# A change to a kernel

A Trainium2 kernel in Tile for eight cores. Each change is traced through the code before it is run; then its result is given, and at the end why.

## The inputs

From the reference program:

~~~python
D_MODEL = 1024
BATCH = 1
SEQ = 512
DEPTH = 1
N_BRANCH = 4
BRANCH_WIDTH = 512
EPS = 1e-6
Q_BLOCK = 128
GM_GROUPS = 4
GM_CHUNK = 128
GM_GROUP_DIM = BRANCH_WIDTH // GM_GROUPS
DSA_HEADS = 4
DSA_HEAD_DIM = BRANCH_WIDTH // DSA_HEADS
DSA_LATENT = 128
IDX_HEADS = 4
IDX_DIM = 64
TOPK_MAX = 256
CONV_WIDTH = 3
FOX_HEADS = 4
FOX_HEAD_DIM = BRANCH_WIDTH // FOX_HEADS
W = BRANCH_WIDTH
IN_SPLITS = (
    W, W, W,
    W, DSA_LATENT, IDX_HEADS * IDX_DIM, IDX_DIM, IDX_HEADS, W,
    W, W, W, W,
    W, W, W, FOX_HEADS, W,
    N_BRANCH * D_MODEL,
)
IN_WIDTH = sum(IN_SPLITS)
kernel_name = "hybrid_parallel_gated_mixers"
_drawn_inputs = setup_float32
def setup_float32(seed: int = 0) -> dict:
    key = jax.random.key(0)
    ks = jax.random.split(key, 16)
    f32 = jnp.float32
    nrm = lambda k, shp, sc: jax.random.normal(k, shp, f32) * sc
    return {
        'x': nrm(ks[0], (BATCH, SEQ, D_MODEL), 1.0),
        'norm_g': 1.0 + nrm(ks[1], (DEPTH, D_MODEL), 0.05),
        'w_in': nrm(ks[2], (DEPTH, D_MODEL, IN_WIDTH), D_MODEL ** -0.5),
        'gm_ln_g': 1.0 + nrm(ks[3], (DEPTH, W), 0.05),
        'gm_ln_b': nrm(ks[4], (DEPTH, W), 0.02),
        'gm_w_s': nrm(ks[5], (DEPTH, GM_GROUPS, GM_CHUNK, GM_CHUNK), GM_CHUNK ** -0.5),
        'gm_b_s': 1.0 + nrm(ks[6], (DEPTH, GM_GROUPS, GM_CHUNK), 0.1),
        'dsa_kv_g': 1.0 + nrm(ks[7], (DEPTH, DSA_LATENT), 0.05),
        'dsa_w_uk': nrm(ks[8], (DEPTH, DSA_HEADS, DSA_LATENT, DSA_HEAD_DIM), DSA_LATENT ** -0.5),
        'dsa_w_uv': nrm(ks[9], (DEPTH, DSA_HEADS, DSA_LATENT, DSA_HEAD_DIM), DSA_LATENT ** -0.5),
        'conv_w': nrm(ks[10], (DEPTH, CONV_WIDTH, W), CONV_WIDTH ** -0.5),
        'fox_b_f': jax.random.uniform(ks[11], (DEPTH, FOX_HEADS), f32, minval=1.0, maxval=4.0),
        'w_branch': nrm(ks[12], (DEPTH, N_BRANCH, W, D_MODEL), W ** -0.5),
        'w_out': nrm(ks[13], (DEPTH, D_MODEL, D_MODEL), 0.5 * D_MODEL ** -0.5),
        'final_g': 1.0 + nrm(ks[14], (D_MODEL,), 0.05),
    }
def setup_float32(seed=0):
    import zlib
    import numpy as np
    out = dict(_drawn_inputs(seed))
    spreads = {}
    factors = {'gm_ln_g': 8.0, 'gm_ln_b': 51.332, 'gm_b_s': 3.536, 'dsa_kv_g': 8.0, 'fox_b_f': 29.088}
    for name, (base, spread) in spreads.items():
        noise = np.random.default_rng([zlib.crc32(name.encode()), seed]).standard_normal(out[name].shape)
        drawn = base * np.exp(spread * noise) if base else spread * noise
        out[name] = __import__('jax').numpy.asarray(drawn.astype(out[name].dtype))
    for name, factor in factors.items():
        out[name] = (out[name] * factor).astype(out[name].dtype)
    return out
def setup_inputs():
    return {k: jnp.asarray(v).astype(jnp.bfloat16) for k, v in setup_float32(0).items()}
~~~

## The kernel

This version passes the check below. Parts that the changes do not touch are left out, as marked.

~~~python
from concourse import mybir
import concourse.bass as bass
import numpy as np
from concourse.libnrt import PhysicalAddress, get_dma_mask_from_physical, physical_to_logical_core_id
BF = mybir.dt.bfloat16
F32 = mybir.dt.float32
F32R = mybir.dt.float32r
I16 = mybir.dt.int16
AF = mybir.ActivationFunctionType
ALU = mybir.AluOpType
GROUPS = [list(range(8))]
BIG = 2.0 ** 100
SCALE = 128.0 ** -0.5
NB = 16
def input_shard_spec():
    g = ("core_b", "hbm")
    return {
        "x": (None, ("core_a", "core_b", "hbm"), None),
        "gm_w_s": (None, g, None, None),
        "gm_b_s": (None, g, None),
        "gm_ln_g": (None, g),
        "gm_ln_b": (None, g),
        "fox_b_f": (None, g),
    }
def _chip_cores(arm, node):
    cores = range(arm % 128 // 8 * 8, arm % 128 // 8 * 8 + 8)
    return {physical_to_logical_core_id(k, node) % 8: k for k in cores}
def _positions():
    i = np.arange(128)
    pos = np.zeros((8, 128, 3), np.float32)
    for r in range(8):
        pos[r, :, 0] = 64 * r + i % 64
        for qt in range(2):
            pos[r, :, 1 + qt] = 256 * qt + 64 * (i // 32) + 32 * (r // 4) + i % 32
    return pos
def kernel(tc, ins, outs):
# ... lines 37 to 39 left out
    win = ins["w_in"][0].rearrange("(k p) c -> p k c", p=128)
    v, s, t, g = nc.vector, nc.scalar, nc.tensor, nc.gpsimd
    E = mybir.EngineType
    with tc.sbuf_pool(name="sb", bufs=1) as pool, tc.psum_pool(name="ps", bufs=1) as pp, tc.manual_schedule(
        engines={E.PE, E.Activation, E.DVE, E.Pool, E.SP}
    ):
        def T(name, shape, dt=BF, tag=None, bufs=1):
            if tag is None:
                return pool.tile(shape, dt, name=name)
            return pool.tile(shape, dt, name=name, tag=tag, bufs=bufs)
        def F2(name, shape=(128, 512)):
            return T(name, list(shape), F32, "f2k", 8)
        def P(name, shape, dt, tag, bufs):
            return pp.tile(list(shape), dt, name=name, tag=tag, bufs=bufs)
        def pj(name, shape=(128, 512), dt=F32):
            return P(name, shape, dt, "pj", 3)
        def at(name, shape=(128, 512), dt=F32):
            return P(name, shape, dt, "at", 2)
        def sm(name, shape=(128, 512), dt=F32):
            return P(name, shape, dt, "sm", 1)
        def br(name, shape=(128, 512), dt=F32):
            return P(name, shape, dt, "br", 2)
        def gate(dst):
            g.memset(dst[(slice(0, 1),) * len(dst.shape)], 0.0)
        def load(dst, src):
            nc.sync.dma_start(out=dst, in_=src)
        x_hr = T("x_hr", [128, 512])
        load(x_hr[0:64, :], ins["x"][0][:, 0:512])
        nc.scalar.dma_start(out=x_hr[64:128, :], in_=ins["x"][0][:, 512:1024])
        warm = T("warm", [128, 512])
# ... lines 70 to 78 left out
        identb = T("identb", [128, 128])
# ... lines 80 to 89 left out
        pid = nc.sync.partition_id()
        h_i = pid % 4
# ... lines 92 to 95 left out
        load(pos[:], pos_d[bass.ds(pid, 1), :, :].rearrange("a p c -> (a p) c"))
        def wtile(name, n):
            return T(name, [128, 8, n])
        def wload(w, expr, n):
            load(w[:], win[:, :, bass.ds(expr, n)])
        w_dk = wtile("w_dk", 128)
# ... lines 102 to 112 left out
        cst = T("cst", [128, 8, 2, 66])
        g.memset(cst[:, 0, :, 0:2], 0.0)
        lsx = T("lsx", [128, 8], F32)
# ... lines 116 to 121 left out
        tri = trit[:]
# ... lines 123 to 128 left out
        zq_r = T("zq_r", [128, 8, 2, 64])
        c_r = T("c_r", [128, 8, 2, 66])
        g_r = T("g_r", [128, 8, 4, 64])
# ... lines 132 to 136 left out
        with tc.collective(replica_groups=GROUPS, shared_outs=shared, sems=10) as cc:
            def a2a(i, dst, src):
                cc.remote_dma_broadcast_einops(dst, src, remote_sem=cc.sems[i], rearrange="R p (S f) -> S p R f")
            def recv(i, tile):
                cc.wait_inc(cc.sems[i], 16, acquire=[tile[:]])
# ... lines 142 to 182 left out
            for hf in range(2):
                recv(hf, hall[hf])
            v.tensor_tensor(out=lo[:], in0=xg[:], in1=hi[:], op=ALU.subtract)
            w_dv = T("w_dv", [128, 8, 129])
            gate(w_dv[:])
            load(w_dv[:, :, 0:128], win[:, :, bass.ds(6084 + h_i * 128, 128)])
            load(w_dv[:, :, 128:129], win[:, :, bass.ds(6596 + h_i, 1)])
            def H(k):
                return hall[k // 4][:, k % 4].rearrange("p r f -> p (r f)")
            c_ps = br("c_ps", (64, 128))
            sp_p = at("sp_p", (64, 324))
            def mm_sp(x, o, c0, n, start, stop):
                for k in range(8):
                    t.matmul(o, lhsT=x[:, k, :], rhs=w_sp[k // 4][:, k % 4, c0:c0 + n], start=start and k == 0, stop=stop and k == 7)
            mm_sp(hi, c_ps[:], 0, 128, True, True)
            mm_sp(hi, sp_p[:, 256:324], 384, 68, True, False)
            mm_sp(lo, sp_p[:, 256:324], 384, 68, False, True)
            mm_sp(hi, sp_p[:, 0:256], 128, 256, True, False)
            mm_sp(lo, sp_p[:, 0:256], 128, 256, False, True)
            cj = T("cj", [64, 128])
            cs = T("cs", [64, 1], F32)
            s.activation(out=cj[:], in_=c_ps[:], func=AF.Square, scale=rstd[0:64, :], accum_out=cs[:])
            cms = T("cms", [64, 1], F32)
            g.tensor_scalar(out=cms[:], in0=cs[:], scalar1=1.0 / 128, scalar2=1e-6, op0=ALU.mult, op1=ALU.add)
            crs = T("crs", [64, 1], F32)
            g.tensor_tensor(out=crs[:], in0=cms[:], in1=mhalf[0:64, 0:1], op=ALU.pow)
            tin = T("tin", [64, 1280])
            kif = T("kif", [64, 64], F32)
            def q4(ap):
                return ap.rearrange("p (h f) -> p h f", h=4).unsqueeze(2).to_broadcast([64, 4, 2, 64])
            def q5(ap):
                return ap.rearrange("p (h d f) -> p h d f", h=4, d=2)
            cr2 = T("cr2", [64, 1], F32)
            v.tensor_tensor(out=cr2[:], in0=crs[:], in1=rstd[0:64, :], op=ALU.mult)
            v.scalar_tensor_tensor(out=tin[:, 0:128], in0=c_ps[:], scalar=cr2[:], in1=kvg[0:64, :], op0=ALU.mult, op1=ALU.mult)
            v.tensor_scalar(out=kif[:], in0=sp_p[:, 256:320], scalar1=rstd[0:64, :], scalar2=None, op0=ALU.mult)
            v.tensor_copy(out=tin[:, 128:192], in_=kif[:])
            v.tensor_tensor(out=tin[:, 192:256], in0=kif[:], in1=tin[:, 128:192], op=ALU.subtract)
            tt_p = sm("tt_p", (128, 10, 64), BF)
            for j in (0, 1):
                t.transpose(tt_p[:, j, :], tin[:, 128 * j:128 * j + 128], identb[0:64, 0:64])
            tsend = T("tsend", [128, 2, 64])
            v.tensor_copy(out=tsend[:], in_=tt_p[:, 0:2, :])
            cc.remote_dma_broadcast_einops(
                tall[:].rearrange("p x s -> p (x s)"), tsend[:].rearrange("p x f -> p (x f)"),
                remote_sem=cc.sems[2], repeat="R p (j f) -> S p (j R f)", sizes=dict(f=64))
            recv(2, tall)
            s.copy(out=q5(tin[:, 256:768]), in_=q4(sp_p[:, 0:256]))
            kd_p = pj("kd_p")
            def mm_kd(k0):
                for k in range(k0, k0 + 4):
                    t.matmul(kd_p[:], lhsT=w_dk[:, k, :], rhs=H(k), start=k == 0, stop=k == 7)
            mm_kd(0)
            kdT = T("kdT", [128, 512])
            w_av = wtile("w_av", 128)
            gate(w_av[:])
            wload(w_av, 512 + h_i * 128, 128)
            w_zq = wtile("w_zq", 256)
            wload(w_zq, 1024 + pid * 256 + p_i * 452 + ((pid // 2) % 2) * p_i * 3588, 256)
            w_dq = wtile("w_dq", 128)
            wload(w_dq, 5060 + h_i * 128, 128)
            bff = T("bff", [128, 1])
            load(bff[:], ins["fox_b_f"][0].partition_broadcast(128))
            w_au = wtile("w_au", 128)
            wload(w_au, h_i * 128, 128)
            w_g = [T("w_g%d" % i, [128, 8, 256]) for i in range(2)]
            for i in range(2):
                wload(w_g[i], 7112 + 256 * i + pid * 512, 256)
            gws = T("gws", [128, 128])
            load(gws[:], ins["gm_w_s"][0, 0])
            gbs = T("gbs", [1, 128])
            load(gbs[:], ins["gm_b_s"][0])
            lng = T("lng", [128, 128])
            load(lng[:], ins["gm_ln_g"][0].partition_broadcast(128))
            lnb = T("lnb", [128, 128])
            load(lnb[:], ins["gm_ln_b"][0].partition_broadcast(128))
            w_c = wtile("w_c", 256)
            wload(w_c, 3012 + pid * 256, 256)
            v.tensor_tensor(out=q5(tin[:, 768:1280]), in0=q4(sp_p[:, 0:256]), in1=q5(tin[:, 256:768]), op=ALU.subtract)
            for j in range(2, 10):
                t.transpose(tt_p[:, j, :], tin[:, 128 * j:128 * j + 128], identb[0:64, 0:64])
            qiT = T("qiT", [128, 8, 64])
            v.tensor_copy(out=qiT[:], in_=tt_p[:, 2:10, :])
            wsel = T("wsel", [128, 2], F32)
            for i in range(2):
                v.tensor_copy(out=wsel[64 * i:64 * i + 64, :], in_=sp_p[:, 320 + 2 * i:322 + 2 * i])
            wd = [T("wd%d" % i, [128, 128], F32) for i in range(2)]
            for i in range(2):
                v.tensor_scalar(out=wd[i][:], in0=i2, scalar1=wsel[:, i:i + 1], scalar2=None, op0=ALU.mult)
            c01 = T("c01", [128, 512])
            cneg = T("cneg", [128, 512])
            v.tensor_scalar(out=c01[:], in0=kidx[:], scalar1=pos[:, 0:1], scalar2=None, op0=ALU.is_le)
            v.tensor_scalar(out=cneg[:], in0=kidx[:], scalar1=pos[:, 0:1], scalar2=-32768.0, op0=ALU.is_gt, op1=ALU.mult)
            mm_kd(4)
            hp = T("hp", [128, 8, 8, 32])
            for i in range(2):
                v.tensor_copy(
                    out=hp[:, 4 * i:4 * i + 4],
                    in_=hall[i][:].rearrange("p k r (a f) -> p k r a f", a=2)[:, :, :, bass.ds(vp, 1), :].rearrange("p k r a f -> p k r (a f)"))
            def HP(k):
                return hp[:, k].rearrange("p r f -> p (r f)")
# ... lines 284 to 298 left out
            def mm_vd(kb):
                for k in range(8):
                    t.matmul(vd_p[kb // 2][:, kb % 2, :], lhsT=H(k)[:, 128 * kb:128 * kb + 128], rhs=w_dv[:, k, :], start=k == 0, stop=k == 7)
# ... lines 302 to 322 left out
            R = {}
            queues = {e: [] for e in ("PE", "ACT", "DVE", "POOL", "SP")}
            done = set()
            def op(eng, name, deps=()):
                def reg(fn):
                    queues[eng].append((name, tuple(deps), fn))
                    return fn
                return reg
            def flush():
                while any(queues.values()):
                    moved = False
                    for e in queues:
                        while queues[e] and all(d in done for d in queues[e][0][1]):
                            nm, _, fn = queues[e].pop(0)
                            fn()
                            done.add(nm)
                            moved = True
                    assert moved, {e: q[0][:2] for e, q in queues.items() if q}
# ... lines 341 to 347 left out
            ls, pre = lsx[:, 0:4], lsx[:, 4:8]
            wb = {n: T("wb%d" % n, [128, 4, 1024]) for n in range(4)}
            w_uk = T("w_uk", [128, 4, 128])
            w_uv = T("w_uv", [128, 4, 128])
            cw = T("cw", [128, 3, 4])
            cw12 = T("cw12", [12, 128])
            fg = T("fg", [128, 512])
            w_o = [T("w_o%d" % i, [128, 2, 1024]) for i in range(4)]
            wov = ins["w_out"][0].rearrange("(k p) c -> p k c", p=128)
            def wb_load(n):
                load(wb[n][:], ins["w_branch"][0, n].rearrange("(w p) d -> p w d", p=128))
            @op("SP", "ld1", ["gate1"])
            def _():
                load(w_uk[:], ins["dsa_w_uk"][0].rearrange("h l d -> l h d"))
                load(cw12[:], ins["conv_w"][0].rearrange("j (b p) -> (j b) p", p=128))
                wb_load(2)
            @op("SP", "ld2", ["gate2"])
            def _():
                wb_load(0)
                load(w_uv[:], ins["dsa_w_uv"][0].rearrange("h l d -> l h d"))
                wb_load(3)
            @op("SP", "ld3", ["gate3"])
            def _():
                wb_load(1)
            @op("SP", "ld3b", ["gate3b"])
            def _():
                for i in range(3):
                    load(w_o[i][:], wov[:, 2 * i:2 * i + 2, :])
            @op("SP", "ld4", ["gate4"])
            def _():
                for hf in range(2):
                    load(fg[64 * hf:64 * hf + 64, :], ins["final_g"][512 * hf:512 * hf + 512].partition_broadcast(64))
                load(w_o[3][:], wov[:, 6:8, :])
            def mm8(out_, lhs, rhs):
                for k in range(8):
                    t.matmul(out_, lhsT=lhs(k), rhs=rhs(k), start=k == 0, stop=k == 7)
            @op("PE", "va")
            def _():
                p = R["va"] = pj("va_p", (128, 4, 128))
                for c in range(4):
                    mm8(p[:, c, :], lambda k: H(k)[:, 128 * c:128 * c + 128], lambda k: w_av[:, k, :])
            def pe_proj(name, w, off):
                @op("PE", name)
                def _():
                    p = R[name] = pj(name + "_p")
                    mm8(p[:], lambda k: w[:, k, off:off + 128], H)
            def pe_half(name, w):
                @op("PE", name)
                def _():
                    p = R[name] = pj(name + "_p", (128, 256))
                    mm8(p[:], lambda k: w[:, k, :], HP)
# ... lines 399 to 403 left out
            def _():
                p = R["cum"] = sm("cum_p", (128, 4))
                t.matmul(p[:], lhsT=tri, rhs=ls, start=True, stop=False)
                t.matmul(p[:], lhsT=ones_f[:], rhs=pre, start=False, stop=True)
            pe_proj("g0", w_g[0], 0)
            @op("PE", "ck", ["cumb"])
            def _():
                p = R["ck"] = sm("ck_p")
                for kb in range(4):
                    t.matmul(p[:, 128 * kb:128 * kb + 128], lhsT=R["cumb"][:, kb, :], rhs=ident, start=True, stop=True)
            pe_proj("g1", w_g[0], 128)
            @op("PE", "ws", ["ld1"])
            def _():
                p = R["ws"] = br("wsT_p", (128, 128), BF)
                t.transpose(p[:], gws[:], identb[:])
                p = R["cwp"] = br("cw_p", (128, 12), BF)
                t.transpose(p[:], cw12[:], identb[0:12, 0:12])
            pe_proj("c0", w_c, 0)
            pe_proj("c1", w_c, 128)
            @op("PE", "lgd", ["qdT"])
            def _():
                R["lgd"] = []
                for qt in range(2):
                    nk = 256 * (qt + 1)
                    lg = (sm, br)[qt]("lgd%d" % qt, (128, nk))
                    t.matmul(lg[:], lhsT=R["qdT"][:, 128 * qt:128 * qt + 128], rhs=kdT[:, 0:nk], start=True, stop=True)
                    R["lgd"].append(lg)
            @op("PE", "uk", ["ld1"])
            def _():
                p = R["uk"] = pj("ukT_p", (128, 4, 128), BF)
                for i in range(4):
                    t.transpose(p[:, i, :], w_uk[:, i, :], identb[:])
            @op("PE", "cn")
            def _():
                p = R["cn"] = pj("cn_p", (128, 4, 128), BF)
                for i in range(4):
                    t.transpose(p[:, i, :], tall[:, 0, 128 * i:128 * i + 128], identb[:])
            pe_proj("g2", w_g[1], 0)
            @op("PE", "ql", ["ukT", "zq_send"])
            def _():
                p = R["ql"] = pj("ql_p", (128, 4, 64))
                for i in range(4):
                    t.matmul(p[:, i, :], lhsT=R["ukT"][:, i, :], rhs=zf[:, 4 + i, :], start=True, stop=True)
            @op("PE", "lgb", ["qlT"])
            def _():
                R["lgb"] = []
                for j in range(2):
                    lg = at("lgb%d" % j)
                    t.matmul(lg[:], lhsT=R["qlT"][:, 128 * j:128 * j + 128], rhs=tall[:, 0, :], start=True, stop=True)
                    R["lgb"].append(lg)
            pe_proj("g3", w_g[1], 128)
            def pe_pt(nm, nk):
                @op("PE", nm + "_pt", [nm + "_e", nm + "_dg"])
                def _():
                    p = R[nm + "_pt"] = pj(nm + "_pt", (128, nk // 128, 128))
                    for kb in range(nk // 128):
                        t.matmul(p[:, kb, :], lhsT=R[nm + "_e"][:, 128 * kb:128 * kb + 128], rhs=R[nm + "_dg"][:], start=True, stop=True)
            def pe_yd(qt):
                @op("PE", "yd%d" % qt, ["d%d_ptb" % qt])
                def _():
                    p = R["yd%d" % qt] = br("yd_p%d" % qt, (128, 128))
                    nb = 2 * (qt + 1)
                    for kb in range(nb):
                        t.matmul(p[:], lhsT=vd[:, kb, :], rhs=R["d%d_ptb" % qt][:, kb, :], start=kb == 0, stop=kb == nb - 1)
            def pe_ol(j):
                @op("PE", "ol%d" % j, ["b%d_ptb" % j])
                def _():
                    p = R["ol%d" % j] = at("ol_p%d" % j, (128, 128))
                    for kb in range(4):
                        t.matmul(p[:], lhsT=R["cnat"][:, kb, :], rhs=R["b%d_ptb" % j][:, kb, :], start=kb == 0, stop=kb == 3)
            def pe_branch(n, y):
                @op("PE", "br%d" % n, [y, "wb%d" % n])
                def _():
                    p = R["br%d" % n] = br("b_p%d" % n, (128, 8, 64))
                    for j in range(8):
                        for w in range(4):
                            t.matmul(p[:, j, :], lhsT=wb[n][:, w, 128 * j:128 * j + 128], rhs=R[y][:, w, :], start=w == 0, stop=w == 3)
# ... lines 481 to 487 left out
            def _():
                p = R["mix"] = br("mix_p", (128, 4, 64))
                t.matmul(p[:].rearrange("p c f -> p (c f)"), lhsT=ones_r[:], rhs=R["gbsp"][:].rearrange("p c r f -> p (c r f)"), start=True, stop=False)
                for c in range(4):
                    t.matmul(p[:, c, :], lhsT=R["vn"][:, c, :], rhs=R["wsTp"][:].rearrange("p r f -> p (r f)"), start=False, stop=c == 3)
# ... lines 493 to 495 left out
            def _():
                p = R["o"] = at("o_p", (128, 4, 64))
                for i in range(4):
                    t.matmul(p[:, i, :], lhsT=w_uv[:, i, :], rhs=R["ol"][:, 64 * i:64 * i + 64], start=True, stop=True)
# ... lines 500 to 504 left out
            def _():
                R["br1"] = [br("b_p1%d" % i, (128, 4, 64)) for i in range(2)]
                for j in range(8):
                    for w in range(4):
                        t.matmul(R["br1"][j // 4][:, j % 4, :], lhsT=wb[1][:, w, 128 * j:128 * j + 128], rhs=R["yb"][:, w, :], start=w == 0, stop=w == 3)
            def act_copy(name, dep, mk, src=None):
                @op("ACT", name, [dep])
                def _():
                    d = R[name] = mk()
                    s.copy(out=d[:], in_=(src or (lambda: R[dep][:]))())
            @op("ACT", "vas", ["va"])
            def _():
                s.copy(out=vas[:], in_=R["va"][:])
            @op("ACT", "fl", ["fa"])
            def _():
                fe = T("fe", [128, 4], F32)
                s.activation(out=fe[:], in_=R["fa"][:], func=AF.Exp)
                R["fl"] = T("fl", [128, 4], F32)
                s.activation(out=R["fl"][:], in_=fe[:], func=AF.Ln, bias=1.0)
            def act_z(b):
                @op("ACT", "zst%d" % b, ["z%d" % b])
                def _():
                    s.copy(out=zst[:, :, b, :], in_=R["z%d" % b][:].rearrange("p (r f) -> p r f", r=8))
            def act_g(b):
                @op("ACT", "gst%d" % b, ["g%d" % b])
                def _():
                    s.activation(out=gst[:, :, b, :], in_=R["g%d" % b][:].rearrange("p (r f) -> p r f", r=8), func=AF.Tanh, scale=0.5)
            def act_c(b):
                @op("ACT", "cst%d" % b, ["c%d" % b])
                def _():
                    cv = R["c%d" % b][:].rearrange("p (r f) -> p r f", r=8)
                    s.copy(out=cst[:, :, b, 2:66], in_=cv)
                    s.copy(out=cst[:, 1:8, b, 0:2], in_=cv[:, 0:7, 62:64])
# ... lines 538 to 544 left out
            def _():
                R["cks"] = F2("cks")
                s.mul(R["cks"][:], R["ck"][:], -1.0 / SCALE)
            act_g(1)
            @op("ACT", "vn0", ["nmr"])
            def _():
                R["vn0"] = F2("vn0", (128, 4, 128))
                for c in range(4):
                    s.activation(out=R["vn0"][:, c, :], in_=vas[:, c, :], func=AF.Identity, scale=R["ar"][:, c:c + 1], bias=R["nmr"][:, c:c + 1])
            act_c(0)
            @op("ACT", "zt", ["zq_send"])
            def _():
                z = R["zt"] = T("zt", [128, 16, 64])
                s.activation(out=z[:, 0:4, :], in_=zf[:, 0:4, :], func=AF.Tanh, scale=0.5)
                s.activation(out=z[:, 8:16, :], in_=zf[:, 8:16, :], func=AF.Tanh, scale=0.5)
# ... lines 560 to 562 left out
            def act_exp(nm, nk):
                @op("ACT", nm + "_e", [nm + "_lo"])
                def _():
                    e = R[nm + "_e"] = T(nm + "_e", [128, nk], BF, "ex", 3)
                    z = R[nm + "_z"] = T(nm + "_z", [128, 2], F32)
                    s.activation(out=e[:], in_=R[nm + "_lo"][:], func=AF.Exp, bias=R[nm + "_m"][:, 1:2], scale=SCALE, accum_out=z[:, 0:1])
# ... lines 569 to 573 left out
            def _():
                R["ct"] = T("ct", [128, 4, 64])
                s.activation(out=R["ct"][:], in_=cf[:, 12:16, 2:66], func=AF.Tanh, scale=0.5)
            def act_pt(nm, nk):
                act_copy(nm + "_ptb", nm + "_pt", lambda: T(nm + "_ptb", [128, nk // 128, 128]))
            def act_yd(qt):
                @op("ACT", "ydT%d" % qt, ["yd%d" % qt])
                def _():
                    if qt == 0:
                        R["ydT"] = T("ydT", [128, 256])
                    s.copy(out=R["ydT"][:, 128 * qt:128 * qt + 128], in_=R["yd%d" % qt][:])
            act_exp("b0", 512)
            act_exp("b1", 512)
            act_g(3)
            act_pt("d1", 512)
            act_pt("b0", 512)
            act_pt("b1", 512)
            act_yd(0)
            act_yd(1)
            @op("ACT", "ol", ["ol1"])
            def _():
                R["ol"] = T("ol", [128, 256])
                for j in range(2):
                    s.copy(out=R["ol"][:, 128 * j:128 * j + 128], in_=R["ol%d" % j][:])
            qj = T("qj", [128, 512], BF, tag="junk", bufs=1)
            cand = [T("cand%d" % n, [128, 1], F32) for n in range(NB)]
            sj = T("sj", [128, 18], F32)
            cur = [cand0]
            def topk(n):
                @op("DVE", "topk%d" % n)
                def _():
                    e = min(n + 3, 17)
                    v.tensor_scalar(out=qj[:], in0=qs[:], scalar1=cur[0][:], scalar2=None, op0=ALU.is_ge, op1=ALU.add, accum_out=cnts[:, 1 + n:2 + n])
                    v.scalar_tensor_tensor(out=sj[:, 0:e], in0=cnts[:, 0:e], scalar=128.0, in1=steps[:, 0:e], op0=ALU.is_ge, op1=ALU.mult, accum_out=cand[n][:])
                    cur[0] = cand[n]
# ... lines 609 to 611 left out
            def _():
                bffs = T("bffs", [128, 1], F32)
                v.tensor_copy(out=bffs[:], in_=bff[:])
                v.tensor_scalar(out=ff[:], in0=ff[:], scalar1=bffs[:], scalar2=None, op0=ALU.add)
                R["fa"] = T("fa", [128, 4], F32)
                v.scalar_tensor_tensor(out=R["fa"][:], in0=ff[:], scalar=-1.0, in1=ff[:], op0=ALU.mult, op1=ALU.min)
            topk(2)
            @op("DVE", "stats", ["vas"])
            def _():
                for c in range(4):
                    v.bn_stats(out=st[:, c, :], in_=vas[:, c, :])
# ... lines 623 to 625 left out
            def _():
                v.scalar_tensor_tensor(out=ls, in0=ff[:], scalar=0.0, in1=R["fl"][:], op0=ALU.min, op1=ALU.subtract)
                v.tensor_tensor_scan(out=pre[:, 1:4], data0=ls[:, 0:3], data1=ls[:, 0:3], initial=0.0, op0=ALU.add, op1=ALU.bypass)
# ... lines 629 to 632 left out
            def _():
                st4 = T("st4", [128, 4, 4, 6], F32)
                v.tensor_copy(out=st4[:].rearrange("p c r x -> p r c x"), in_=st_r[:, bass.ds(vp * 4, 4), :, :])
                mv = R["mv"] = T("mv", [128, 4, 2], F32)
                for c in range(4):
                    v.bn_aggr(out=mv[:, c, :], in_=st4[:, c, :, :].rearrange("p r x -> p (r x)"))
                R["av"] = T("av", [128, 4], F32)
                v.tensor_scalar(out=R["av"][:], in0=mv[:, :, 1], scalar1=1e-6, scalar2=None, op0=ALU.add)
# ... lines 641 to 644 left out
            def _():
                R["nmr"] = T("nmr", [128, 4], F32)
                v.scalar_tensor_tensor(out=R["nmr"][:], in0=R["mv"][:, :, 0], scalar=-1.0, in1=R["ar"][:], op0=ALU.mult, op1=ALU.mult)
            topk(11)
            topk(12)
            topk(13)
            topk(14)
            @op("DVE", "wsTp", ["ws"])
            def _():
                v.tensor_copy(out=cw[:].rearrange("p j b -> p (j b)"), in_=R["cwp"][:])
                wsT = T("wsT", [128, 128])
                v.tensor_tensor(out=wsT[:], in0=R["ws"][:], in1=tri, op=ALU.mult)
                R["wsTp"] = T("wsTp", [128, 2, 32])
                R["gbsp"] = T("gbsp", [1, 4, 2, 32])
                def part(src):
                    return src[:].rearrange("p (r a f) -> p r a f", r=2, a=2)[:, :, bass.ds(vp, 1), :].rearrange("p r a f -> p r (a f)")
                v.tensor_copy(out=R["gbsp"][:], in_=part(gbs).unsqueeze(1).to_broadcast([1, 4, 2, 32]))
                v.tensor_copy(out=R["wsTp"][:], in_=part(wsT))
            topk(15)
            eq = T("eq", [128, 512])
# ... lines 665 to 668 left out
            def _():
                thr = cur[0]
                v.tensor_scalar(out=eq[:], in0=qs[:], scalar1=thr[:], scalar2=-BIG, op0=ALU.is_equal, op1=ALU.mult)
                v.tensor_scalar(out=qj[:], in0=qs[:], scalar1=thr[:], scalar2=None, op0=ALU.is_gt, op1=ALU.add, accum_out=n1[:, 0:1])
                R["cumq"] = F2("cumq")
                v.tensor_tensor_scan(out=R["cumq"][:], data0=eq[:], data1=eq[:], initial=0.0, op0=ALU.add, op1=ALU.bypass)
                v.tensor_scalar(out=n1[:, 1:2], in0=n1[:, 0:1], scalar1=-128.0, scalar2=BIG, op0=ALU.add, op1=ALU.mult)
                v.tensor_scalar(out=lt[:], in0=qs[:], scalar1=thr[:], scalar2=-BIG, op0=ALU.is_lt, op1=ALU.mult)
                e2 = T("e2", [128, 512])
                v.scalar_tensor_tensor(out=e2[:], in0=R["cumq"][:], scalar=n1[:, 1:2], in1=eq[:], op0=ALU.is_lt, op1=ALU.mult)
                R["e2"] = e2
            def dve_lo(nm, lgk, idx, nk, bias):
                def fn():
                    lo_ = R[nm + "_lo"] = T(nm + "_lo", [128, nk], F32, "f2k", 8)
                    m = R[nm + "_m"] = T(nm + "_m", [128, 2], F32)
                    v.tensor_tensor_reduce(out=lo_[:], in0=R[lgk][idx][:], in1=bias(), scale=1.0, scalar=-3.0e38, op0=ALU.add, op1=ALU.max, accum_out=m[:, 0:1])
                    v.tensor_scalar(out=m[:, 1:2], in0=m[:, 0:1], scalar1=-SCALE, scalar2=None, op0=ALU.mult)
                return fn
# ... lines 687 to 689 left out
            def _():
                v.tensor_tensor(out=bb[:], in0=lt[:], in1=R["e2"][:], op=ALU.add)
            zs = T("zs", [128, 16, 64])
            @op("DVE", "zs", ["zt"])
            def _():
                zt = R["zt"]
                v.scalar_tensor_tensor(out=zs[:, 0:4, :], in0=zt[:, 0:4, :], scalar=1.0, in1=zf[:, 0:4, :], op0=ALU.add, op1=ALU.mult)
                v.scalar_tensor_tensor(out=zs[:, 8:16, :], in0=zt[:, 8:16, :], scalar=1.0, in1=zf[:, 8:16, :], op0=ALU.add, op1=ALU.mult)
            for j in range(2):
                op("DVE", "b%d_lo" % j, ["lgb"])(dve_lo("b%d" % j, "lgb", j, 512, lambda: bb[:]))
            def dve_dg(nm):
                @op("DVE", nm + "_dg", [nm + "_e"])
                def _():
                    z = R[nm + "_z"]
                    v.reciprocal(out=z[:, 1:2], in_=z[:, 0:1])
                    dg = R[nm + "_dg"] = T(nm + "_dg", [128, 128])
                    v.tensor_scalar(out=dg[:], in0=identb[:], scalar1=z[:, 1:2], scalar2=None, op0=ALU.mult)
            dve_dg("d0")
            @op("DVE", "d0_ptb", ["d0_pt"])
            def _():
                R["d0_ptb"] = T("d0_ptb", [128, 2, 128])
                v.tensor_copy(out=R["d0_ptb"][:], in_=R["d0_pt"][:])
            dve_dg("d1")
            dve_dg("b0")
            dve_dg("b1")
            @op("DVE", "yc", ["ct", "conv"])
            def _():
                czs = T("czs", [128, 4, 64])
                v.scalar_tensor_tensor(out=czs[:], in0=R["ct"][:], scalar=1.0, in1=cf[:, 12:16, 2:66], op0=ALU.add, op1=ALU.mult)
                v.tensor_tensor(out=czs[:], in0=czs[:], in1=cf[:, 0:4, 2:66], op=ALU.mult)
                R["yc"] = T("yc", [128, 4, 64])
                v.tensor_tensor(out=R["yc"][:], in0=czs[:], in1=R["conv"][:], op=ALU.mult)
            @op("DVE", "yaT", ["mix", "uaT"])
            def _():
                R["yaT"] = T("yaT", [128, 256])
                v.tensor_tensor(out=R["yaT"][:], in0=R["mix"][:].rearrange("p c f -> p (c f)"), in1=R["uaT"][:], op=ALU.mult)
            @op("DVE", "yb", ["o"])
            def _():
                R["yb"] = T("yb", [128, 4, 64])
                v.tensor_tensor(out=R["yb"][:], in0=R["o"][:], in1=zs[:, 8:12, :], op=ALU.mult)
            def dve_y(name, yr, z0, dep):
                @op("DVE", name, [dep])
                def _():
                    y = R[name] = T(name, [128, 4, 64])
                    v.tensor_tensor(
                        out=y[:].rearrange("q h (p f) -> q p h f", p=2), in0=yr[:].rearrange("q (p h) f -> q p h f", p=2),
                        in1=zs[:, z0:z0 + 4, :].rearrange("q h (p f) -> q p h f", p=2), op=ALU.mult)
            acc = [None]
            def dve_last():
                @op("DVE", "add1", ["br1", "g_send"])
                def _():
                    R["mT"] = []
                    for i in range(2):
                        o = F2("bl%d" % i, (128, 4, 64))
                        v.scalar_tensor_tensor(out=o[:], in0=gf[:, 1, 4 * i:4 * i + 4], scalar=1.0, in1=R["br1"][i][:], op0=ALU.add, op1=ALU.mult)
                        m = T("mT%d" % i, [128, 4, 64])
                        v.tensor_tensor(out=m[:], in0=acc[0][:, 4 * i:4 * i + 4], in1=o[:], op=ALU.add)
                        R["mT"].append(m)
            def dve_add(n, last=False):
                @op("DVE", "add%d" % n, ["br%d" % n, "g_send"])
                def _():
                    o = F2("bo%d" % n, (128, 8, 64))
                    v.scalar_tensor_tensor(out=o[:], in0=gf[:, n], scalar=1.0, in1=R["br%d" % n][:], op0=ALU.add, op1=ALU.mult)
                    if acc[0] is not None:
                        o2 = T("mT", [128, 8, 64]) if last else F2("ba%d" % n, (128, 8, 64))
                        v.tensor_tensor(out=o2[:], in0=acc[0][:], in1=o[:], op=ALU.add)
                        o = o2
                    acc[0] = o
            dve_y("ya", ya_r, 0, "ya_send")
            dve_y("yd", yd_r, 12, "yd_send")
            dve_add(2)
            dve_add(0)
            dve_add(3)
            dve_last()
            def send(name, i, tile, dst, src, dep, gated=None, a2=True):
                @op("POOL", name, dep)
                def _():
                    if a2:
                        a2a(i, dst, src())
                    else:
                        cc.remote_dma_broadcast_einops(dst, src(), remote_sem=cc.sems[i], repeat="R p f -> S p R f")
                    recv(i, tile)
                if gated:
                    @op("POOL", gated[0])
                    def _():
                        gate(gated[1][:])
            send("st_send", 6, st_r, st_r[:].rearrange("p r c x -> p r (c x)"), lambda: st[:].rearrange("p c x -> p (c x)"), ["stats"], ("gate1", w_uk), a2=False)
            send("zq_send", 3, zq_r, zq_r[:].rearrange("p r b f -> p r (b f)"), lambda: zst[:].rearrange("p s b f -> p (s b f)"), ["zst1"], ("gate2", wb[0]))
            @op("POOL", "ar", ["av"])
            def _():
                R["ar"] = T("ar", [128, 4], F32)
                g.tensor_tensor(out=R["ar"][:], in0=R["av"][:], in1=mhalf[:], op=ALU.pow)
            @op("POOL", "bd", ["cks"])
            def _():
                R["bd"] = []
                for qt in range(2):
                    b_ = F2("bd%d" % qt)
                    nk = 256 * (qt + 1)
                    g.tensor_tensor(out=b_[:, 0:nk], in0=R["cks"][:, 0:nk], in1=cmd[qt][:, 0:nk], op=ALU.add)
                    R["bd"].append(b_)
            @op("POOL", "gate3")
            def _():
                gate(wb[1][:])
            @op("POOL", "vn", ["vn0"])
            def _():
                R["vn"] = T("vn", [128, 4, 128])
                g.tensor_tensor(out=R["vn0"][:], in0=R["vn0"][:], in1=lng[:].unsqueeze(1).to_broadcast([128, 4, 128]), op=ALU.mult)
                g.tensor_tensor(out=R["vn"][:], in0=R["vn0"][:], in1=lnb[:].unsqueeze(1).to_broadcast([128, 4, 128]), op=ALU.add)
            send("c_send", 4, c_r, c_r[:].rearrange("p r b f -> p r (b f)"), lambda: cst[:].rearrange("p s b f -> p (s b f)"), ["cst1"], ("gate3b", w_o[0]))
            @op("POOL", "conv", ["wsTp"])
            def _():
                cy = T("cy", [128, 4, 66])
                g.tensor_tensor(out=cy[:], in0=cf[:, 4:8, :], in1=cf[:, 8:12, :], op=ALU.mult)
                ca = [T("ca%d" % j, [128, 4, 64], F32) for j in range(3)]
                for j in range(3):
                    g.tensor_tensor(out=ca[j][:], in0=cy[:, :, j:j + 64], in1=cw[:, j, :].unsqueeze(2).to_broadcast([128, 4, 64]), op=ALU.mult)
                g.tensor_tensor(out=ca[0][:], in0=ca[0][:], in1=ca[1][:], op=ALU.add)
                g.tensor_tensor(out=ca[0][:], in0=ca[0][:], in1=ca[2][:], op=ALU.add)
                R["conv"] = ca[0]
            send("g_send", 5, g_r, g_r[:].rearrange("p r b f -> p r (b f)"), lambda: gst[:].rearrange("p s b f -> p (s b f)"), ["gst3"])
            send("yd_send", 8, yd_r, yd_r[:], lambda: R["ydT"][:], ["ydT1"])
            send("ya_send", 7, ya_r, ya_r[:], lambda: R["yaT"][:], ["yaT"], ("gate4", fg))
            done.update(["wb%d" % n for n in range(4)])
            order = {
                "PE": "va z0 z1 qd ua cum g0 ck g1 ws uk cn lgd c0 ql lgb c1 g2 g3 d0_pt d1_pt b0_pt b1_pt yd0 yd1 mix ol0 ol1 br2 o br0 br3 br1",
                "ACT": "vas fl zst0 zst1 qdT uaT cumb gst0 cks gst1 ukT cnat vn0 d0_e cst0 qlT d1_e zt cst1 gst2 ct b0_e b1_e gst3 d1_ptb b0_ptb b1_ptb ydT0 ydT1 ol",
                "DVE": "topk0 topk1 fa topk2 stats topk3 topk4 lsx topk5 topk6 topk7 av topk8 topk9 topk10 nmr topk11 topk12 d0_lo topk13 wsTp d1_lo topk14 topk15 sel1 bb b0_lo b1_lo d0_dg d1_dg zs b0_dg b1_dg d0_ptb yc yaT yb ya yd add2 add0 add3 add1",
            }
            for e, names in order.items():
                by = {q[0]: q for q in queues[e]}
# ... lines 820 to 822 left out
            mT = R["mT"]
            f_o = [sm("f_o0", (128, 256)), br("f_o1", (128, 256))]
            for c in range(2):
                for k in range(8):
# ... lines 827 to 866 left out
~~~

## The check

Each version is built for the chip and then run in the instruction-level simulator with its race detector on. The run must end, and the outputs must be finite and agree with the reference within bounds. A version can fail by a data race, a semaphore race, a deadlock, NaN or inf, wrong values, a read of memory that it has not written, or a refusal by the build. The simulator fills memory that was never written with NaN and refuses most reads of bytes that still belong to an earlier tile. Tile gives a tile its slot at its first write; tiles of one tag take their slots in the order in which the code first writes them, while other ready work may be reordered; a deadlock over slots is found when the kernel is built. The race detector takes semaphore waits and drains, with what follows from them, as order. Queue order serves between TensorE's matmuls and transposes, except in the row-tile case below; on another engine it does not order a compute instruction's write after an earlier compute instruction's read, whatever the distance. It also counts as data races, when nothing orders them, two engines on one PSUM bank and 32-partition quadrant, reads included; two matmuls from different row tiles of one tiling mode into one bank and quadrant; and two Pool instructions in which different Q7 cores both read or both write the same 16 partitions, the cores being counted from each operand's start partition. A wait on an engine's compute instruction covers its earlier compute instructions. Most reads of SBUF or PSUM bytes last written under another tensor's name are refused, padding included.

## Change 1, to the kernel above

~~~diff
--- before.py
+++ after.py
@@ -183,10 +183,6 @@
             for hf in range(2):
                 recv(hf, hall[hf])
             v.tensor_tensor(out=lo[:], in0=xg[:], in1=hi[:], op=ALU.subtract)
-            w_dv = T("w_dv", [128, 8, 129])
-            gate(w_dv[:])
-            load(w_dv[:, :, 0:128], win[:, :, bass.ds(6084 + h_i * 128, 128)])
-            load(w_dv[:, :, 128:129], win[:, :, bass.ds(6596 + h_i, 1)])
             def H(k):
                 return hall[k // 4][:, k % 4].rearrange("p r f -> p (r f)")
             c_ps = br("c_ps", (64, 128))
@@ -195,9 +191,10 @@
                 for k in range(8):
                     t.matmul(o, lhsT=x[:, k, :], rhs=w_sp[k // 4][:, k % 4, c0:c0 + n], start=start and k == 0, stop=stop and k == 7)
             mm_sp(hi, c_ps[:], 0, 128, True, True)
-            mm_sp(hi, sp_p[:, 256:324], 384, 68, True, False)
+            t.matmul(sp_p[:], lhsT=warm[:, 0:64], rhs=warm[:, 0:324], start=True, stop=False)
+            mm_sp(hi, sp_p[:, 256:324], 384, 68, False, False)
+            mm_sp(hi, sp_p[:, 0:256], 128, 256, False, False)
             mm_sp(lo, sp_p[:, 256:324], 384, 68, False, True)
-            mm_sp(hi, sp_p[:, 0:256], 128, 256, True, False)
             mm_sp(lo, sp_p[:, 0:256], 128, 256, False, True)
             cj = T("cj", [64, 128])
             cs = T("cs", [64, 1], F32)
@@ -232,10 +229,12 @@
             def mm_kd(k0):
                 for k in range(k0, k0 + 4):
                     t.matmul(kd_p[:], lhsT=w_dk[:, k, :], rhs=H(k), start=k == 0, stop=k == 7)
-            mm_kd(0)
             kdT = T("kdT", [128, 512])
+            w_dv = T("w_dv", [128, 8, 129])
+            gate(w_dv[:])
+            load(w_dv[:, :, 0:128], win[:, :, bass.ds(6084 + h_i * 128, 128)])
+            load(w_dv[:, :, 128:129], win[:, :, bass.ds(6596 + h_i, 1)])
             w_av = wtile("w_av", 128)
-            gate(w_av[:])
             wload(w_av, 512 + h_i * 128, 128)
             w_zq = wtile("w_zq", 256)
             wload(w_zq, 1024 + pid * 256 + p_i * 452 + ((pid // 2) % 2) * p_i * 3588, 256)
@@ -243,11 +242,7 @@
             wload(w_dq, 5060 + h_i * 128, 128)
             bff = T("bff", [128, 1])
             load(bff[:], ins["fox_b_f"][0].partition_broadcast(128))
-            w_au = wtile("w_au", 128)
-            wload(w_au, h_i * 128, 128)
             w_g = [T("w_g%d" % i, [128, 8, 256]) for i in range(2)]
-            for i in range(2):
-                wload(w_g[i], 7112 + 256 * i + pid * 512, 256)
             gws = T("gws", [128, 128])
             load(gws[:], ins["gm_w_s"][0, 0])
             gbs = T("gbs", [1, 128])
@@ -257,10 +252,16 @@
             lnb = T("lnb", [128, 128])
             load(lnb[:], ins["gm_ln_b"][0].partition_broadcast(128))
             w_c = wtile("w_c", 256)
+            wload(w_g[0], 7112 + pid * 512, 256)
             wload(w_c, 3012 + pid * 256, 256)
+            wload(w_g[1], 7368 + pid * 512, 256)
+            w_au = wtile("w_au", 128)
+            wload(w_au, h_i * 128, 128)
             v.tensor_tensor(out=q5(tin[:, 768:1280]), in0=q4(sp_p[:, 0:256]), in1=q5(tin[:, 256:768]), op=ALU.subtract)
             for j in range(2, 10):
                 t.transpose(tt_p[:, j, :], tin[:, 128 * j:128 * j + 128], identb[0:64, 0:64])
+            mm_kd(0)
+            mm_kd(4)
             qiT = T("qiT", [128, 8, 64])
             v.tensor_copy(out=qiT[:], in_=tt_p[:, 2:10, :])
             wsel = T("wsel", [128, 2], F32)
@@ -273,7 +274,6 @@
             cneg = T("cneg", [128, 512])
             v.tensor_scalar(out=c01[:], in0=kidx[:], scalar1=pos[:, 0:1], scalar2=None, op0=ALU.is_le)
             v.tensor_scalar(out=cneg[:], in0=kidx[:], scalar1=pos[:, 0:1], scalar2=-32768.0, op0=ALU.is_gt, op1=ALU.mult)
-            mm_kd(4)
             hp = T("hp", [128, 8, 8, 32])
             for i in range(2):
                 v.tensor_copy(
@@ -355,29 +355,29 @@
             w_o = [T("w_o%d" % i, [128, 2, 1024]) for i in range(4)]
             wov = ins["w_out"][0].rearrange("(k p) c -> p k c", p=128)
             def wb_load(n):
-                load(wb[n][:], ins["w_branch"][0, n].rearrange("(w p) d -> p w d", p=128))
+                for i in range(2):
+                    load(wb[n][:, 2 * i:2 * i + 2, :], ins["w_branch"][0, n].rearrange("(w p) d -> p w d", p=128)[:, 2 * i:2 * i + 2, :])
             @op("SP", "ld1", ["gate1"])
             def _():
                 load(w_uk[:], ins["dsa_w_uk"][0].rearrange("h l d -> l h d"))
                 load(cw12[:], ins["conv_w"][0].rearrange("j (b p) -> (j b) p", p=128))
+                wb_load(3)
+            @op("SP", "ld2", ["gate2"])
+            def _():
                 wb_load(2)
-            @op("SP", "ld2", ["gate2"])
-            def _():
+                load(w_uv[:], ins["dsa_w_uv"][0].rearrange("h l d -> l h d"))
                 wb_load(0)
-                load(w_uv[:], ins["dsa_w_uv"][0].rearrange("h l d -> l h d"))
-                wb_load(3)
             @op("SP", "ld3", ["gate3"])
             def _():
                 wb_load(1)
             @op("SP", "ld3b", ["gate3b"])
             def _():
-                for i in range(3):
+                for i in range(4):
                     load(w_o[i][:], wov[:, 2 * i:2 * i + 2, :])
             @op("SP", "ld4", ["gate4"])
             def _():
                 for hf in range(2):
                     load(fg[64 * hf:64 * hf + 64, :], ins["final_g"][512 * hf:512 * hf + 512].partition_broadcast(64))
-                load(w_o[3][:], wov[:, 6:8, :])
             def mm8(out_, lhs, rhs):
                 for k in range(8):
                     t.matmul(out_, lhsT=lhs(k), rhs=rhs(k), start=k == 0, stop=k == 7)
@@ -587,7 +587,6 @@
             act_g(3)
             act_pt("d1", 512)
             act_pt("b0", 512)
-            act_pt("b1", 512)
             act_yd(0)
             act_yd(1)
             @op("ACT", "ol", ["ol1"])
@@ -712,6 +711,10 @@
             dve_dg("d1")
             dve_dg("b0")
             dve_dg("b1")
+            @op("DVE", "b1_ptb", ["b1_pt"])
+            def _():
+                R["b1_ptb"] = T("b1_ptb", [128, 4, 128])
+                v.tensor_copy(out=R["b1_ptb"][:], in_=R["b1_pt"][:])
             @op("DVE", "yc", ["ct", "conv"])
             def _():
                 czs = T("czs", [128, 4, 64])
@@ -757,9 +760,9 @@
                     acc[0] = o
             dve_y("ya", ya_r, 0, "ya_send")
             dve_y("yd", yd_r, 12, "yd_send")
+            dve_add(3)
             dve_add(2)
             dve_add(0)
-            dve_add(3)
             dve_last()
             def send(name, i, tile, dst, src, dep, gated=None, a2=True):
                 @op("POOL", name, dep)
@@ -774,7 +777,7 @@
                     def _():
                         gate(gated[1][:])
             send("st_send", 6, st_r, st_r[:].rearrange("p r c x -> p r (c x)"), lambda: st[:].rearrange("p c x -> p (c x)"), ["stats"], ("gate1", w_uk), a2=False)
-            send("zq_send", 3, zq_r, zq_r[:].rearrange("p r b f -> p r (b f)"), lambda: zst[:].rearrange("p s b f -> p (s b f)"), ["zst1"], ("gate2", wb[0]))
+            send("zq_send", 3, zq_r, zq_r[:].rearrange("p r b f -> p r (b f)"), lambda: zst[:].rearrange("p s b f -> p (s b f)"), ["zst1"], ("gate2", wb[2]))
             @op("POOL", "ar", ["av"])
             def _():
                 R["ar"] = T("ar", [128, 4], F32)
@@ -787,15 +790,12 @@
                     nk = 256 * (qt + 1)
                     g.tensor_tensor(out=b_[:, 0:nk], in0=R["cks"][:, 0:nk], in1=cmd[qt][:, 0:nk], op=ALU.add)
                     R["bd"].append(b_)
-            @op("POOL", "gate3")
-            def _():
-                gate(wb[1][:])
             @op("POOL", "vn", ["vn0"])
             def _():
                 R["vn"] = T("vn", [128, 4, 128])
                 g.tensor_tensor(out=R["vn0"][:], in0=R["vn0"][:], in1=lng[:].unsqueeze(1).to_broadcast([128, 4, 128]), op=ALU.mult)
                 g.tensor_tensor(out=R["vn"][:], in0=R["vn0"][:], in1=lnb[:].unsqueeze(1).to_broadcast([128, 4, 128]), op=ALU.add)
-            send("c_send", 4, c_r, c_r[:].rearrange("p r b f -> p r (b f)"), lambda: cst[:].rearrange("p s b f -> p (s b f)"), ["cst1"], ("gate3b", w_o[0]))
+            send("c_send", 4, c_r, c_r[:].rearrange("p r b f -> p r (b f)"), lambda: cst[:].rearrange("p s b f -> p (s b f)"), ["cst1"], ("gate3", wb[1]))
             @op("POOL", "conv", ["wsTp"])
             def _():
                 cy = T("cy", [128, 4, 66])
@@ -806,14 +806,15 @@
                 g.tensor_tensor(out=ca[0][:], in0=ca[0][:], in1=ca[1][:], op=ALU.add)
                 g.tensor_tensor(out=ca[0][:], in0=ca[0][:], in1=ca[2][:], op=ALU.add)
                 R["conv"] = ca[0]
-            send("g_send", 5, g_r, g_r[:].rearrange("p r b f -> p r (b f)"), lambda: gst[:].rearrange("p s b f -> p (s b f)"), ["gst3"])
+            send("g_send", 5, g_r, g_r[:].rearrange("p r b f -> p r (b f)"), lambda: gst[:].rearrange("p s b f -> p (s b f)"), ["gst3"], ("gate3b", w_o[0]))
             send("yd_send", 8, yd_r, yd_r[:], lambda: R["ydT"][:], ["ydT1"])
             send("ya_send", 7, ya_r, ya_r[:], lambda: R["yaT"][:], ["yaT"], ("gate4", fg))
             done.update(["wb%d" % n for n in range(4)])
             order = {
-                "PE": "va z0 z1 qd ua cum g0 ck g1 ws uk cn lgd c0 ql lgb c1 g2 g3 d0_pt d1_pt b0_pt b1_pt yd0 yd1 mix ol0 ol1 br2 o br0 br3 br1",
-                "ACT": "vas fl zst0 zst1 qdT uaT cumb gst0 cks gst1 ukT cnat vn0 d0_e cst0 qlT d1_e zt cst1 gst2 ct b0_e b1_e gst3 d1_ptb b0_ptb b1_ptb ydT0 ydT1 ol",
-                "DVE": "topk0 topk1 fa topk2 stats topk3 topk4 lsx topk5 topk6 topk7 av topk8 topk9 topk10 nmr topk11 topk12 d0_lo topk13 wsTp d1_lo topk14 topk15 sel1 bb b0_lo b1_lo d0_dg d1_dg zs b0_dg b1_dg d0_ptb yc yaT yb ya yd add2 add0 add3 add1",
+                "PE": "va z0 cum z1 ck qd ws lgd g0 c0 c1 d0_pt d1_pt uk cn ql lgb yd0 yd1 g1 g2 g3 ua b0_pt b1_pt mix ol0 ol1 br3 o br2 br0 br1",
+                "ACT": "fl vas zst0 cumb zst1 cks qdT gst0 cst0 cst1 d0_e d1_e ukT cnat qlT vn0 d1_ptb zt ydT0 ydT1 gst1 gst2 ct b0_e b1_e gst3 uaT b0_ptb ol",
+                "DVE": "topk0 fa topk1 topk2 lsx topk3 topk4 stats topk5 topk6 topk7 d0_lo topk8 d1_lo av topk9 d0_dg d1_dg topk10 nmr topk11 d0_ptb topk12 topk13 wsTp topk14 topk15 sel1 bb b0_lo b1_lo zs b0_dg b1_dg b1_ptb yd yc yaT add3 yb ya add2 add0 add1",
+                "POOL": "st_send gate1 bd zq_send gate2 ar c_send gate3 yd_send vn conv g_send gate3b ya_send gate4",
             }
             for e, names in order.items():
                 by = {q[0]: q for q in queues[e]}
~~~

### Trace

1. The diff, hunk by hunk.
 - `w_dv`, its gate and its two loads move from after `recv(hf, hall[hf])` to after `recv(2, tall)`.
 - The `sp_p` group (tag `at`, 64 x 324 fp32) now opens with a `warm` x `warm` matmul, start=True; the four `mm_sp` calls follow with start=False.
 - `mm_kd(0)` and `mm_kd(4)` (tag `pj`) move behind the transposes j = 2..9. `gate(w_av[:])` goes.
 - The loads of `w_au`, `w_g` and `w_c` are reordered.
 - `wb_load` is split in two halves; ld1 to ld4 carry other weights.
 - `b1_ptb` moves from ACT to DVE.
 - `dve_add(3)` is registered first.
 - gate2 now touches `wb[2]`; gate3 belongs to `c_send`, gate3b to `g_send`.
 - `order` is rewritten for PE, ACT and DVE, and a POOL line is added. This touches the slots of PSUM tags `pj` (3), `at` (2), `sm` (1), `br` (2).

2. `sp_p` group. 324 fp32 are 1296 bytes, inside one 2 KiB bank. The opening matmul covers columns 0..323 and partitions 0..63, so every written-bit of those columns is set and the later matmuls add. By the Trainium skill's PSUM page, start clears the whole bank's bits in the written quadrants; only one start now runs there, so neither column range loses its bits. The result is right if `warm` holds zeros. The write of `warm` is in lines left out; the value cannot be confirmed there. bf16 operands and an fp32 output are legal.

3. Moved loads. `w_g[0]` at 7112 + pid*512 and `w_g[1]` at 7368 + pid*512: 7112 + 256 = 7368, the same columns as before. For pid = 7 the last column is 7368 + 3584 + 255 = 11207, and IN_WIDTH is 1536 + 1476 + 2048 + 2052 + 4096 = 11208, in bounds. `w_av` loses its gate but still sits behind the `w_dv` load on the SP queue; the gate only delayed it, and the load writes all of `w_av`.

4. `mm_kd`. `kd_p` gets its slot at its first matmul. Between the old and new places no other printed line writes a `pj` tile. k = 0..3 then 4..7, start at 0, stop at 7: unchanged sum.

5. Weights under the gates. `wb_load(n)` writes [0:2] and [2:4], four blocks together. ld1 loads `wb[3]`, ld2 `wb[2]` and `wb[0]`, ld3 `wb[1]`, ld3b all four `w_o`. Each gate writes one element of a tile whose load follows: `w_uk`, `wb[2]`, `wb[1]`, `w_o[0]`, `fg`. All tiles are still loaded once.

6. Are the `order` names complete? PE: 33 names before and after. ACT: 30 before, 29 after (`b1_ptb` left). DVE gains exactly `b1_ptb`. POOL lists 15 names; the registered ones are five-plus gates and sends: st_send, gate1, zq_send, gate2, ar, bd, vn, c_send, gate3, conv, g_send, gate3b, yd_send, ya_send, gate4, also 15. The top-k chain stays in ascending n. `acc` starts with add3 and is read by add2, add0, add1 in that order. These close.

7. `pj`, three slots. The new PE sequence is va z0 z1 qd g0 c0 c1 d0_pt d1_pt uk cn ql g1 ... (taking the hidden projections as `pj`). When `ql` is written, d1_pt is unread, because ACT runs `... ukT cnat qlT vn0 d1_ptb`. Must `ql` wait for `d1_ptb`, which sits behind `qlT`? Slots come from a free pool: `cn`, written before `ql`, can take uk's slot once `ukT` has read it, and `cnat`, which frees cn's slot, stands ahead of `qlT` on ACT. So `ql` need not take d1_pt's slot. Strict rotation would make a cycle here, but free-pool allocation does not require one.

8. `br`, two slots. The PE order now begins `va z0 cum z1 ck qd ws lgd`. The op `ws` writes two `br` tiles:
 `p = R["ws"] = br("wsT_p", (128, 128), BF)` and `p = R["cwp"] = br("cw_p", (128, 12), BF)`.
 With `return P(name, shape, dt, "br", 2)` these two fill the tag. The next PE op, `lgd`, loops qt = 0, 1 with `lg = (sm, br)[qt]("lgd%d" % qt, (128, nk))`. For qt = 0 the tile is `sm`; for qt = 1 it is `br` with nk = 512, a third `br` tile. Its first matmul needs one of `wsT_p` and `cw_p` to be released.

9. Who releases them? `cw_p` is read by `in_=R["cwp"][:]` and `wsT_p` by `in0=R["ws"][:]`, both inside the DVE op `wsTp`. No other printed line reads either. So lgd1 waits for `wsTp`, whichever free slot is chosen.

10. Where does `wsTp` stand on DVE? New order: `topk7 d0_lo topk8 d1_lo av topk9 d0_dg d1_dg topk10 nmr topk11 d0_ptb topk12 topk13 wsTp`. `d1_lo` is ahead of it. `dve_lo` reads `R[lgk][idx][:]`; the lines that register d0_lo and d1_lo are left out, but the other tile `lgd` makes is lgd1, and the 512-wide d1 chain (`act_pt("d1", 512)`) can only come from the nk = 512 tile. Also ahead of `wsTp` is `d1_dg`, which depends on `d1_e`, which depends on `d1_lo`.

11. Does that form a cycle? lgd1's matmul waits for a `br` slot; the slot waits for `wsTp`; `wsTp` is behind `d1_lo` in DVE's in-order queue; `d1_lo` reads what lgd1's matmul writes. The cycle is closed. Test against the old order: PE `ws uk cn lgd`, DVE `d0_lo topk13 wsTp d1_lo`. There `wsTp` precedes `d1_lo`; `d0_lo` needs only the `sm` tile, so `wsTp` runs and frees both slots. The old order escapes exactly where the new one does not.

12. Could something break the cycle? `flush` asserts only over named deps, where `lgd` needs `qdT` and `wsTp` needs `ws`; it emits everything without modelling slots, so its assertion does not fire. The queues are under `tc.manual_schedule` with DVE listed, so the printed order is meant to hold. Earlier `br` tiles such as `c_ps` being released adds nothing: the tag has two slots in all, both held.

13. Remaining places. `b1_ptb` on DVE copies PSUM into a bf16 SBUF tile, legal, and comes after b1_dg, which b1_pt needs. POOL puts `yd_send` before `vn`; ydT1 on ACT follows vn0 and needs no `vn`, so nothing loops there.

14. Weighing. The `warm` value is unseen and the `pj` question closes under free-pool allocation. The `br` cycle of steps 8 to 11 rests on the printed orders, holds on every schedule, and is met at build time, before any value is computed. The forecast is a deadlock over the `br` slots between `ws`, `lgd` and `wsTp`.

Verdict before the run: it deadlocks (chance of passing: 3 in 100).

### Result

The version deadlocked.

~~~text
concourse.bass_interp.DeadlockException: Deadlock detected!
Tile lgd1_606 (needed by I-607, InstMatmult from kernel.py::429) is waiting for a slot of tag 'br' of pool 'ps' (bufs=2); all of that tag's slots are held by cw_p_586, wsT_p_584.
If the tiles on a line above must be live at the same time, raise bufs= for their tag or give some of them another tag.
Core 0, ins I-609, InstMatmult from kernel.py::383 deadlocked waiting for instruction I-607, InstMatmult from kernel.py::429 to start in instruction I-609
Core 0, ins I-610, InstMatmult from kernel.py::383 deadlocked waiting for instruction I-609, InstMatmult from kernel.py::383 to start in instruction I-610
Core 0, ins I-611, InstMatmult from kernel.py::383 deadlocked waiting for instruction I-610, InstMatmult from kernel.py::383 to start in instruction I-611
Core 0, ins I-618, InstMatmult from kernel.py::383 deadlocked waiting for instruction I-609, InstMatmult from kernels/tile_own_a
~~~

## Trying a fix

Steps 8 to 11 found it: the message's lgd1_606 waits at I-607 for a `br` slot (bufs=2), held by cw_p_586 and wsT_p_584; the message is cut. The repair puts `wsTp` ahead of `d1_lo` on DVE, which keeps the new PE order and two slots.

~~~diff
--- before.py
+++ after.py
@@ -814,5 +814,5 @@
                 "PE": "va z0 cum z1 ck qd ws lgd g0 c0 c1 d0_pt d1_pt uk cn ql lgb yd0 yd1 g1 g2 g3 ua b0_pt b1_pt mix ol0 ol1 br3 o br2 br0 br1",
                 "ACT": "fl vas zst0 cumb zst1 cks qdT gst0 cst0 cst1 d0_e d1_e ukT cnat qlT vn0 d1_ptb zt ydT0 ydT1 gst1 gst2 ct b0_e b1_e gst3 uaT b0_ptb ol",
-                "DVE": "topk0 fa topk1 topk2 lsx topk3 topk4 stats topk5 topk6 topk7 d0_lo topk8 d1_lo av topk9 d0_dg d1_dg topk10 nmr topk11 d0_ptb topk12 topk13 wsTp topk14 topk15 sel1 bb b0_lo b1_lo zs b0_dg b1_dg b1_ptb yd yc yaT add3 yb ya add2 add0 add1",
+                "DVE": "topk0 fa topk1 topk2 lsx topk3 topk4 stats topk5 topk6 topk7 d0_lo topk8 wsTp d1_lo av topk9 d0_dg d1_dg topk10 nmr topk11 d0_ptb topk12 topk13 topk14 topk15 sel1 bb b0_lo b1_lo zs b0_dg b1_dg b1_ptb yd yc yaT add3 yb ya add2 add0 add1",
                 "POOL": "st_send gate1 bd zq_send gate2 ar c_send gate3 yd_send vn conv g_send gate3b ya_send gate4",
             }
~~~

`wsTp` needs `ws`, whose chain through `ld1`, `gate1` and `stats` lies earlier on every queue, and `d0_lo` needs only the `sm` tile. Both `br` slots are then freed before `d1_lo`, and `yd0` and `yd1` follow its release. No tile is added. The risks left are a hidden `f2k` wait, the three `pj` slots around `ql` and the unseen value of `warm`; they weigh less than the closed cycle. Chance of passing: 81 in 100.

The patched version stopped with an error in the simulator.

~~~text
concourse.bass_interp.WorkerFailure: Worker process crashed during simulation: 1 (exit code 1), 2 (exit code 1), 3 (exit code 1), 4 (exit code 1), 5 (exit code 1), 6 (exit code 1), 7 (exit code 1), 8 (exit code 1)
Worker 1 raised RuntimeError: I-269: start=False matmul into sp_p_235 outside an open accumulation group in that PSUM bank (none started, already stopped, or the data belongs to another group): missing start=True?
(The other workers' errors are in this exception's `raised`, and on stderr.)
~~~

### A second try, on top of the first

The `br` deadlock of the first try is gone; a fault that it hid now shows. Worker 1 reports I-269, a start=False matmul into sp_p_235 outside an open accumulation group. The `warm` matmul is now the only start=True on `sp_p`, and both `hi` calls pass stop False. `mm_sp(lo, sp_p[:, 256:324], 384, 68, False, True)` then sets stop at k == 7. The next line, `mm_sp(lo, sp_p[:, 0:256], 128, 256, False, True)`, adds into the same bank with no new start. Change 1 merged two groups but kept both stops. The repair keeps the group open until its last matmul; a new start there would discard the `hi` sum. The `mix` op shows the pattern: one start over all columns, stop only at c == 3.

~~~diff
--- before.py
+++ after.py
@@ -195,5 +195,5 @@
             mm_sp(hi, sp_p[:, 256:324], 384, 68, False, False)
             mm_sp(hi, sp_p[:, 0:256], 128, 256, False, False)
-            mm_sp(lo, sp_p[:, 256:324], 384, 68, False, True)
+            mm_sp(lo, sp_p[:, 256:324], 384, 68, False, False)
             mm_sp(lo, sp_p[:, 0:256], 128, 256, False, True)
             cj = T("cj", [64, 128])
~~~

One start then opens the bank and one stop, at k == 7 of the last `lo` call, closes it, with 33 matmuls between and including them; `mix` passes with the same form. All reads of `sp_p` come after that stop. The sum still needs `warm` to hold zeros, which rests on a left-out line. That weighs less than the plain match with the message. Chance of passing: 84 in 100.

The patched version passed the check.

The `wsTp` move was first run alone, and with it the build no longer stopped over the slots; the stop edit was run only on top of it. The patched version was not run on a chip. The `wsTp` move cures the slot cycle. The stop edit only quiets the check: the Trainium skill's PSUM page gives stop no observable effect, so the chip's sums are the same either way. The move gives up some freedom: `topk9` to `topk13` now stand behind `wsTp`, which waits for `ws` and its loads.

## Why change 1 failed

The deciding rule for the deadlock is in the code and the message: a slot is held until its tile's last access, here the read in `wsTp`, has run, and each engine keeps its printed order. One closing link needs no left-out line: `wsTp` was also behind `d0_ptb`, which reads what `d0_pt` writes, and `d0_pt` stands behind `lgd` on PE. The earlier DVE order ran `wsTp` before both `d1_lo` and `d0_ptb`.

The second fault follows the simulator's rule, as the message puts it, that a matmul with start=False, issued as `mm_sp` issues it here, needs an open accumulation group in its bank, and that stop closes it. Before the change each of the two column ranges of `sp_p` had its own start and stop, one after the other, so each was complete before the next began. The Trainium skill's PSUM page says that stop leaves the written-bits as they are, so a chip would still add.

On a chip. The build stops while the instructions are being ordered, so no program exists and nothing reaches a chip.

The trace in hindsight. The forecast was right, and by the real cause: steps 8 to 11 reach the wait that the message prints. Step 1 is loose where it says that ld1 to ld4 carry other weights, since ld3 still loads only `wb[1]`, as step 5 has it. Step 10 rested on the left-out registration of `d1_lo`, inferred from the 512-wide tile; it did not use `d0_ptb`, which closes the cycle without that inference. Step 12 assumed that the printed queues are kept; the result bears that out for `lgd` and `wsTp`.

Step 2 followed the starts and the written-bits but not the stops. Its claim that the later matmuls add holds for a chip; the check refused one of them once the slot cycle was gone, a second fault that the trace did not forecast. Step 2 also left the contents of `warm` open: the patched version keeps the opening matmul and its values passed, which fits zeros there. The free-pool answer of step 7 is borne out too, since the patched version keeps the PE order and `ql` still precedes `d1_ptb`.

To carry over. When per-engine orders are rewritten, list for each bounded PSUM tag which tiles are written before the next one and which queued op frees each; if every slot of the tag is held and each can be freed only by an op that stands behind work that needs the waiting tile's write, the orders form a cycle. When accumulation groups in one bank and on the same partitions are merged under one start, follow the stop flags as well: for matmuls issued like those of `mm_sp` here, the check needs the stop to come no earlier than the last matmul that adds, while on a chip the stop makes no difference.
